# A change to a kernel

A Trainium2 kernel in Tile. Each change is traced through the code before it is run; then its result is given, and at the end why.

## The inputs

From the reference program:

~~~python
D_MODEL = 2048
BATCH = 1
SEQ = 512
DEPTH = 1
D_MIX = D_MODEL
D_FF = 4 * D_MODEL
CONV_W = 4
CHUNK = 64
EPS = 1e-6
ROPE_BASE = 10000.0
RWKV_LN_EPS = 64e-5
GDN_HEADS = 4
GDN_DK = D_MIX // 16
GDN_DV = D_MIX // 16
GDN_QK = GDN_HEADS * GDN_DK
GDN_V = GDN_HEADS * GDN_DV
GDN_PW = 2 * GDN_QK + 2 * GDN_V + 2 * GDN_HEADS
RET_HEADS = 4
RET_DV = D_MIX // 16
RET_DK = RET_DV // 2
RET_QK = RET_HEADS * RET_DK
RET_V = RET_HEADS * RET_DV
RET_PW = 2 * RET_QK + 2 * RET_V
M2_HEADS = 8
M2_HEADDIM = D_MIX // 32
M2_GROUPS = 2
M2_STATE = 128
M2_W = M2_HEADS * M2_HEADDIM
M2_BC = M2_GROUPS * M2_STATE
M2_PW = 2 * M2_W + 2 * M2_BC + M2_HEADS
RW_HEADS = 8
RW_N = D_MIX // 32
RW_W = RW_HEADS * RW_N
RW_W_LORA = 32
RW_A_LORA = 32
RW_G_LORA = 96
RW_PW = 3 * RW_W + RW_W_LORA + RW_A_LORA + RW_G_LORA
P_TOTAL = GDN_PW + RET_PW + M2_PW + RW_PW
kernel_name = 'hybrid_parallel_heads_block'
_first_inputs = setup_inputs
_narrow_inputs = setup_inputs
~~~

The reference program's inputs, by name, type and shape:

~~~text
x: float32 [1, 512, 2048]
norm1_w: float32 [1, 2048]
w_in: float32 [1, 2048, 6832]
gdn_conv_w: float32 [1, 4, 1536]
gdn_a_log: float32 [1, 4]
gdn_dt_bias: float32 [1, 4]
gdn_norm_w: float32 [1, 128]
ret_norm_w: float32 [1, 512]
m2_conv_w: float32 [1, 4, 1024]
m2_conv_b: float32 [1, 1024]
m2_a_log: float32 [1, 8]
m2_dt_bias: float32 [1, 8]
m2_d: float32 [1, 8]
m2_norm_w: float32 [1, 512]
rw_mu: float32 [1, 1696]
rw_w0: float32 [1, 512]
rw_w_up: float32 [1, 32, 512]
rw_a0: float32 [1, 512]
rw_a_up: float32 [1, 32, 512]
rw_g_up: float32 [1, 96, 512]
rw_k_k: float32 [1, 512]
rw_k_a: float32 [1, 512]
rw_r_k: float32 [1, 8, 64]
rw_ln_w: float32 [1, 512]
rw_ln_b: float32 [1, 512]
w_out: float32 [1, 2048, 2048]
norm2_w: float32 [1, 2048]
w_ffn_up: float32 [1, 2048, 8192]
w_ffn_down: float32 [1, 8192, 2048]
final_norm_w: float32 [2048]
~~~

## The kernel

This version passes the check below. Parts that the changes do not touch are left out, as marked.

~~~python
import math
from contextlib import ExitStack
import numpy as np
import concourse.bass as bass
import concourse.tile as tile
from concourse import mybir
from concourse._compat import with_exitstack
F32 = mybir.dt.float32
F32R = mybir.dt.float32r
AF = mybir.ActivationFunctionType
ALU = mybir.AluOpType
AX = mybir.AxisListType
PSUM = bass.MemoryType.PSUM
T = 512
D = 2048
DFF = 8192
EPS = 1e-6
RW_EPS = 64e-5
DECAY_C = 0.5 * math.exp(-0.5)
GDN0, RET0, M20, RW0 = 0, 2056, 3592, 5136
ORDER = [("D", 0), ("A", 0), ("D", 1), ("A", 1), ("C", 0), ("D", 2), ("A", 2), ("C", 1), ("D", 3), ("A", 3),
         ("B", 0), ("B", 1)]
QUANTUM = 4
def _blocks():
    r = lambda a, n=128: list(range(a, a + n))
    out = [r(RW0 + 1600, 96) + r(RW0 + 1568, 32),
           r(RW0 + 1536, 32) + r(GDN0 + 2048, 8) + r(M20 + 1536, 8)]
    for kind, j in ORDER:
        if kind == "D":
            out += [r(RW0 + 512 * i + 128 * j) for i in range(3)]
        elif kind == "A":
            out += [r(GDN0 + o + 128 * j) for o in (512, 0, 1024, 1536)]
        elif kind == "C":
            out += [r(M20 + 1024 + 128 * j), r(M20 + 1280 + 128 * j)]
            out += [r(M20 + o + 256 * j) for o in (512, 640, 0, 128)]
        else:
            out += [r(RET0 + 128 * j), r(RET0 + 256 + 128 * j)]
            out += [r(RET0 + o + 256 * j) for o in (512, 640, 1024, 1152)]
    return out
BLOCKS = _blocks()
NBLK = len(BLOCKS)
_P = {}
_np = 0
for _n, _w in [("mu0", 1), ("mu1", 1), ("mu", 12), ("gconv", 48), ("mconv", 32), ("mconvb", 8),
               ("w0", 4), ("a0", 4), ("kk", 4), ("ka", 4), ("rk", 4), ("lnw", 4), ("lnb", 4),
               ("gnw", 1), ("rnw", 4), ("mnw", 4), ("alog", 12), ("dtb", 12), ("md", 8)]:
    _P[_n] = (_np, _w)
    _np += _w
NPAR = _np
_C = {}
_nc = 0
for _n, _w in [("ident", 128), ("uincl", 128), ("mgt", 128), ("mstrict", 128), ("i2", 64),
               ("bones", 128), ("bswap", 128), ("rmask", 128), ("bm4", 4), ("bm8", 8), ("i16", 16),
               ("rl1", 64), ("gl1", 128),
               ("ones", 128), ("qdec", 256), ("kdec", 4), ("rdec", 2)]:
    _C[_n] = (_nc, _w)
    _nc += _w
NCON = _nc
_L = ["reset", "dmask", "cos", "sin"]
def _consts():
    c = np.zeros((128, NCON), np.float32)
    wide = np.zeros((4, 128, 512), np.float32)
    def put(n, a):
        if n in _L:
            wide[_L.index(n)] = a
            return
        o, w = _C[n]
        c[:, o:o + w] = np.broadcast_to(a, (128, w)) if np.ndim(a) < 2 else a
    p = np.arange(128)
    i, j = p[:, None], p[None, :]
    put("ident", (i == j))
    put("uincl", (i <= j))
    put("mgt", (i > j))
    put("mstrict", (i < j))
    put("i2", (i % 64) == p[None, :64])
    put("bones", (i // 64) == (j // 64))
    put("bswap", (i // 64) != (j // 64))
    s, t = i % 64, p[None, :64]
# ... lines 79 to 82 left out
    def level(r, n, b):
        cc = np.arange(n)[None, :]
        return (r // (2 * b) == cc // (2 * b)) & (r % (2 * b) >= b) & (cc % (2 * b) < b)
# ... lines 86 to 104 left out
    def put(n, a, k=0):
        o, _ = _P[n]
        a = np.asarray(a)
        if a.ndim == 1:
            a = a[:, None]
        c[:a.shape[0], o + k:o + k + a.shape[1]] = a
# ... lines 111 to 117 left out
    for n, k in [("w0", "rw_w0"), ("a0", "rw_a0"), ("kk", "rw_k_k"), ("ka", "rw_k_a"), ("rk", "rw_r_k"),
                 ("lnw", "rw_ln_w"), ("lnb", "rw_ln_b"), ("rnw", "ret_norm_w"), ("mnw", "m2_norm_w")]:
        put(n, x[k][0].reshape(4, 128).T)
    put("gnw", x["gdn_norm_w"][0])
    put("alog", np.broadcast_to(np.concatenate([x["gdn_a_log"][0], x["m2_a_log"][0]]), (128, 12)))
    put("dtb", np.broadcast_to(np.concatenate([x["gdn_dt_bias"][0], x["m2_dt_bias"][0]]), (128, 12)))
    put("md", np.broadcast_to(x["m2_d"][0], (128, 8)))
    return c
def _arrays(x):
    x = {k: np.asarray(v) for k, v in x.items()}
    w = x["w_in"][0].reshape(16, 128, -1)
    win = np.zeros((NBLK, 2, 128, 8, 128), np.float32)
    for b, cols in enumerate(BLOCKS):
        part = w[:, :, cols].reshape(2, 8, 128, len(cols)).transpose(0, 2, 1, 3)
        if len(cols) == 128:
            win[b] = part
        else:
            win[b].reshape(2, 128, 1024)[:, :, :8 * len(cols)] = part.reshape(2, 128, -1)
    wout = x["w_out"][0].reshape(8, 2, 128, 4, 512).transpose(3, 0, 2, 1, 4)
    wup = x["w_ffn_up"][0].reshape(2, 8, 128, 64, 128).transpose(3, 0, 2, 1, 4)
    wdn = x["w_ffn_down"][0].reshape(32, 2, 128, 4, 512).transpose(0, 3, 2, 1, 4)
    lora = np.zeros((128, 1024), np.float32)
    lora[:96, :512] = x["rw_g_up"][0]
    lora[96:, :512] = x["rw_a_up"][0]
    lora[:32, 512:] = x["rw_w_up"][0]
    c = np.ascontiguousarray
    return {
        "x": c(x["x"][0]),
        "norms": c(np.stack([x["norm1_w"][0], x["norm2_w"][0], x["final_norm_w"]])),
        "win": c(win.reshape(NBLK, 2, 128, 1024)),
        "wout": c(wout.reshape(4, 8, 128, 1024)),
        "wup": c(wup.reshape(64, 2, 128, 1024)),
        "wdn": c(wdn.reshape(32, 4, 128, 1024)),
        "lora": lora,
        "params": _params(x),
        "consts": _consts()[0],
        "wide": _consts()[1],
    }
class Ctx:
    pass
@with_exitstack
def tile_trunk(ctx: ExitStack, tc: tile.TileContext, ins, out):
    nc = tc.nc
    V, A, PE, G = nc.vector, nc.scalar, nc.tensor, nc.gpsimd
    pool = lambda name, bufs, **kw: ctx.enter_context(tc.tile_pool(name=name, bufs=bufs, **kw))
    cp = pool("c", 1)
    pa = pool("a", 8)
    pw = pool("w", 3)
    pd = pool("d", 1, space=bass.MemoryType.DRAM)
    mix = ExitStack()
    c2 = mix.enter_context(tc.tile_pool(name="c2", bufs=1))
    ps = mix.enter_context(tc.tile_pool(name="s", bufs=1))
    pp = pool("pp", 2, space=PSUM)
    pm = pool("pm", 6, space=PSUM)
    NS, NM = 26, 6
    S = lambda n="s", dt=F32: ps.tile([128, 512], dt, tag="s", name=n, bufs=NS)
    M = lambda n="m": ps.tile([128, 1024], F32, tag="m", name=n, bufs=NM)
    BK = lambda n="bk": pm.tile([128, 512], F32, tag="bk", name=n)
    small = lambda n, w: ps.tile([128, w], F32, tag=f"q{w}", name=n, bufs=6)
    E128 = lambda n: ps.tile([128, 128], F32, tag="e", name=n, bufs=8)
    E8 = lambda n: E128(n).rearrange("p (c j) -> p c j", c=8)
    def keep_o(m, o):
        o_tiles[m] = pd.tile([128, 512], F32, tag=f"o{m}", name=f"o{m}")
        nc.sync.dma_start(o_tiles[m], o)
    ident = cp.tile([128, 128], F32, name="ident")
    con = c2.tile([128, NCON], F32, name="con")
    par = c2.tile([128, NPAR], F32, name="par")
    wide = {}
    def C(n, a=0, w=None):
        if n in _L:
            if n not in wide:
                wide[n] = S(n)
                nc.scalar.dma_start(wide[n], ins["wide"][_L.index(n)])
            return wide[n][:, a:a + (w or 512)]
        return con[:, _C[n][0] + a:_C[n][0] + a + (w or _C[n][1])]
    Pm = lambda n, a=0, w=1: par[:, _P[n][0] + a:_P[n][0] + a + w]
    def bc(ap, shape):
        return ap.broadcast_to(shape)
    def hidden(p):
        return 8 * (p // 4) + p % 4, 8 * (p // 4) + 4 + p % 4
    EARLY = 4
    hq = [pd.tile([128, 8, 4, 256], F32, tag=f"h1_{c}", name=f"h1_{c}") for c in range(8)]
    e11 = [pd.tile([128, 256], F32, tag=f"e{p}", name=f"e{p}") for p in range(EARLY)]
    seq = [(ins["win"][b, q], 8 * len(BLOCKS[b])) for b in range(NBLK) for q in range(2)]
    seq += [(ins["wout"][n, q], 1024) for n in range(4) for q in (6, 7, 0, 1)]
    seq += 2 * [(ins["wout"][n, q], 1024) for n in range(4) for q in (4, 5, 2, 3)]
    seq += [(ins["wup"][hidden(p)[0], q], 1024) for p in range(EARLY) for q in range(2)]
    raws, halves = {}, {}
    st = {"l": 0, "s": 0, "n": 0}
    def halves_of(i, w):
        if 2 <= i < 4:
            return S("wh", F32R), S("wl", F32R)
        return new_halves()
    homes = {t: [(pw, 3)] * 3 for t in ("hi", "lo", "raw")}
    at = {t: -1 for t in homes}
    def rotating(tag, dt):
        at[tag] = (at[tag] + 1) % len(homes[tag])
        p, n = homes[tag][at[tag]]
        return p.tile([128, 1024], dt, tag=tag, name=tag, bufs=n)
    def more_buffers(tag, p, n):
        homes[tag][at[tag] + 1:at[tag] + 1] = [(p, n)] * n
    def new_halves():
        return [rotating(t, F32R) for t in ("hi", "lo")]
    def new_raw():
        return rotating("raw", F32)
    def ahead(more=0, by=V, splits=True):
        while True:
            if splits and st["s"] < min(st["l"], st["n"] + 2 + more):
                r, w = raws.pop(st["s"])
                h, l = halves_of(st["s"], w)
                A.copy(h[:, :w], r[:, :w])
                by.tensor_tensor(l[:, :w], r[:, :w], h[:, :w].bitcast(F32), op=ALU.subtract)
                halves[st["s"]] = (h, l)
                st["s"] += 1
            elif st["l"] < min(len(seq), st["n"] + 4 + more):
# ... lines 233 to 236 left out
                st["l"] += 1
            else:
                return
    def wd(c, i, j, s, q):
        return ins["wdn"][4 * c + 2 * i + q, 2 * j + s]
    sums = {}
    def add_weights():
        late = None
        for c in range(8):
            for s in range(2):
                for q in range(2):
                    for m, y in ((5, wd(c, 0, 0, s, q)), (7, wd(c, 1, 1, s, q))):
                        h = yield
                        pace = cp.tile([128, 2], F32, tag="pace", name="pace", bufs=8)
                        A.copy(pace[:, 0:1], h[:, 0:1].bitcast(F32))
                        G.tensor_tensor(pace[:, 1:2], pace[:, 0:1], mhalf[:, 0:1], op=ALU.mult)
                        d = sums[m, c, s, q] = pd.tile([128, 1024], F32, tag=f"t{m}{c}{s}{q}", name="t")
# ... lines 254 to 261 left out
    def add_one(h):
        try:
            adding.send(h)
        except StopIteration:
            pass
    def weights(more=0):
        ahead(more)
        w = halves.pop(st["n"])
        st["n"] += 1
        return w
    def split(dst_h, dst_l, src):
        A.copy(dst_h, src)
        V.tensor_tensor(dst_l, src, dst_h.bitcast(F32), op=ALU.subtract)
    mhalf = cp.tile([128, 16], F32, name="mhalf")
    phalf = cp.tile([128, 16], F32, name="phalf")
    G.memset(mhalf, -0.5)
    G.memset(phalf, 0.5)
    warm = small("warm", 2)
    A.activation(warm, mhalf[:, 0:2], AF.Tanh)
    EN = mybir.EngineType
    order = []
    def in_order(*engines):
        if order:
            order.pop().__exit__(None, None, None)
        if engines:
            order.append(tc.manual_schedule(engines=set(engines)))
            order[0].__enter__()
    in_order(EN.PE, EN.SP, EN.Activation, EN.DVE)
    xt = {}
    def load_x(t):
        xt[t] = [S(f"x{t}_{i}") for i in range(4)]
        for i in range(4):
            nc.sync.dma_start(xt[t][i], ins["x"][128 * t:128 * t + 128, 512 * i:512 * i + 512])
# ... lines 295 to 300 left out
    def rsqrt(dst, src, n):
        G.tensor_tensor(dst, src, mhalf[:, :n], op=ALU.pow)
    def squares(ss, src, i):
        A.activation(S("junk"), src, AF.Square, accum_out=ss[:, i:i + 1])
    def mean_rsqrt(src, ss=None):
        s1 = small("s1", 2)
        if ss is None:
            ss = small("ss", 4)
            for i in range(4):
                squares(ss, src[i], i)
        V.tensor_reduce(s1[:, 0:1], ss, axis=AX.X, op=ALU.add)
        V.tensor_scalar(s1[:, 0:1], s1[:, 0:1], 1.0 / D, EPS, op0=ALU.mult, op1=ALU.add)
        rsqrt(s1[:, 1:2], s1[:, 0:1], 1)
        return s1[:, 1:2]
    def norm_i(src, rs, row, dst, i):
        V.scalar_tensor_tensor(dst[i], src[i], rs, row[i], op0=ALU.mult, op1=ALU.mult)
    def norm(src, rs, row, dst):
        for i in range(4):
            norm_i(src, rs, row, dst, i)
    def norm_T(xn, ah, al, t, chunks=range(4)):
        for i in chunks:
            bk = BK()
            for k in range(4):
                PE.transpose(bk[:, 128 * k:128 * k + 128], xn[i][:, 128 * k:128 * k + 128], ident)
            c = slice(128 * t, 128 * t + 128)
            split(ah[i][:, :, c], al[i][:, :, c], bk.rearrange("p (k t) -> p k t", k=4))
    AT = lambda n: pa.tile([128, 4, 512], F32R, tag="a", name=n)
# ... lines 328 to 340 left out
    ahead(by=G)
# ... lines 342 to 350 left out
    hb, omu, oka, hn, hmd = (c2.tile([128, w], F32, name=n) for n, w in
                             (("hb", 8), ("omu", 14), ("oka", 4), ("hn", 9), ("hmd", 8)))
    def derived():
        A.mul(hb[:, 0:4], Pm("w0", 0, 4), 0.5)
        A.mul(hb[:, 4:8], Pm("a0", 0, 4), 0.5)
        V.tensor_scalar(omu, Pm("mu0", 0, 14), -1.0, 1.0, op0=ALU.mult, op1=ALU.add)
        V.tensor_scalar(oka, Pm("ka", 0, 4), -1.0, 1.0, op0=ALU.mult, op1=ALU.add)
        A.mul(hn[:, 0:5], Pm("gnw", 0, 5), 0.5)
        A.mul(hmd, Pm("md", 0, 8), 0.5)
    blk = [0]
    def proj():
        w = len(BLOCKS[blk[0]])
        blk[0] += 1
        acc = pp.tile([128, 512], F32, tag="pp", name="acc")
        n = 0
        for q in range(2):
            h, l = weights()
            for k in range(8):
# ... lines 369 to 371 left out
                for a, b in ((wh, rh), (wh, rl), (wl, rh)):
                    PE.matmul(acc[:w], a, b, start=n == 0, stop=n == 47)
                    n += 1
                    if n % QUANTUM == 0 and n < 48:
                        yield "Q"
        ahead()
# ... lines 378 to 380 left out
    def lora_proj():
        wts = [halves.pop(i) for i in range(4)]
        st["n"] = 4
        accs = [pp.tile([128, 512], F32, tag="pp", name="acc") for _ in range(2)]
        for th in range(2):
            ts = slice(256 * th, 256 * th + 256)
            for b in range(2):
                w, n = len(BLOCKS[b]), 0
                for kk in range(16):
# ... lines 390 to 393 left out
                    for x, y in ((wh, rh), (wh, rl), (wl, rh)):
                        PE.matmul(accs[b][:w, ts], x, y, start=n == 0, stop=n == 47)
                        n += 1
                for i in range(4) if th == 0 else ():
                    norm_T(xt[2 + b], ahi, alo, 2 + b, (i,))
                    if b == 0:
# ... lines 400 to 407 left out
    def shift(acc, mu, om, rows=slice(0, 128), dst=None):
        m = dst if dst is not None else S("mix")
        A.activation(m[rows], acc[rows], AF.Copy, scale=om[rows])
        V.scalar_tensor_tensor(m[rows, 1:512], acc[rows, 0:511], mu[rows], m[rows, 1:512], op0=ALU.mult, op1=ALU.add)
        return m
    keep = c2.tile([128, 4, 60], F32, name="keep")
    lx = {}
    def lora_blocks():
        b0, b1 = yield from lora_proj()
        m0 = S("m0")
        shift(b0, Pm("mu0"), omu[:, 0:1], dst=m0)
        A.activation(m0[:96], m0[:96], AF.Tanh, scale=0.5)
        V.tensor_scalar(m0[:96], m0[:96], 0.5, 0.5, op0=ALU.mult, op1=ALU.add)
        lx["m0"] = m0
        m1 = S("m1")
        shift(b1, Pm("mu1"), omu[:, 1:2], rows=slice(0, 32), dst=m1)
        A.activation(m1[:32], m1[:32], AF.Tanh)
        A.copy(m1[32:48], b1[32:48])
        lx["m1"] = m1
        yield "P"
        yield 4
        bk = BK()
        for c in range(4):
            PE.transpose(bk[:, 16 * c:16 * c + 16], m1[32:48, 128 * c:128 * c + 128], ident[32:48, 32:48])
        b3 = bk[:, 0:64].rearrange("p (c k) -> p c k", c=4)
        beta, dt, la = keep[:, :, 0:4], keep[:, :, 4:16], keep[:, :, 16:28]
        A.activation(beta, b3[:, :, 0:4], AF.Tanh, scale=0.5)
        V.tensor_scalar(beta, beta, 0.5, 0.5, op0=ALU.mult, op1=ALU.add)
        u = ps.tile([128, 6, 48], F32, tag="u6", name="u", bufs=1)
        v = lambda i: u[:, i].rearrange("p (c k) -> p c k", c=4)
        V.tensor_tensor(v(0), b3[:, :, 4:16], bc(Pm("dtb", 0, 12).unsqueeze(1), (128, 4, 12)), op=ALU.add)
        A.activation(u[:, 1], u[:, 0], AF.Abs)
        A.activation(u[:, 1], u[:, 1], AF.Exp, scale=-1.0)
        V.tensor_scalar(u[:, 2], u[:, 1], 2.0, None, op0=ALU.add)
        V.reciprocal(u[:, 2], u[:, 2])
        V.tensor_tensor(u[:, 2], u[:, 2], u[:, 1], op=ALU.mult)
        V.tensor_tensor(u[:, 3], u[:, 2], u[:, 2], op=ALU.mult)
        V.tensor_scalar(u[:, 4], u[:, 3], 2.0 / 19, None, op0=ALU.mult)
        for k in range(8, 0, -1):
            V.scalar_tensor_tensor(u[:, 4], u[:, 4], 2.0 / (2 * k + 1), u[:, 3], op0=ALU.add, op1=ALU.mult)
        V.scalar_tensor_tensor(u[:, 4], u[:, 4], 2.0, u[:, 2], op0=ALU.add, op1=ALU.mult)
        V.tensor_scalar(u[:, 5], u[:, 0], 0.0, None, op0=ALU.max)
        V.tensor_tensor(dt, v(4), v(5), op=ALU.add)
        ea = small("ea", 12)
        A.activation(ea, Pm("alog", 0, 12), AF.Exp)
        V.scalar_tensor_tensor(la, dt, -1.0, bc(ea.unsqueeze(1), (128, 4, 12)), op0=ALU.mult, op1=ALU.mult)
        lx["beta"], lx["dt"], lx["la"] = beta, dt, la
        yield 12
        lc = small("lc", 48)
        V.tensor_copy(lc.rearrange("p (c k) -> p c k", c=4), la)
        bk = BK()
        for i, m in enumerate(("uincl", "mgt", "ones")):
            PE.matmul(bk[:, 48 * i:48 * i + 48], C(m), lc, start=True, stop=True)
        ex = c2.tile([128, 3, 4, 12], F32, name="ex")
        A.activation(ex.rearrange("p a c k -> p (a c k)"), bk[:, 0:144], AF.Exp)
        lx["eg"], lx["etail"], lx["etot"] = ex[:, 0], ex[:, 1], ex[:, 2]
    def inverse_base(LT16, cnt):
        XT16 = E8("XT16")[:, :cnt]
        V.tensor_copy(XT16, bc(C("i16").unsqueeze(1), (128, cnt, 16)))
        for i in range(15, 0, -1):
            xi, tm = E8("xi")[:, :cnt], E8("xm")[:, :cnt]
            w = slice(i, 16)
            V.stream_shuffle(xi[:, :, w], XT16[:, :, w], [(p // 16) * 16 + i for p in range(32)])
            V.tensor_tensor(tm[:, :, w], xi[:, :, w], bc(LT16[:, :, i:i + 1], (128, cnt, 16 - i)), op=ALU.mult)
            V.tensor_tensor(XT16[:, :, w], XT16[:, :, w], tm[:, :, w], op=ALU.subtract)
            yield 1
        return XT16
    def rwkv(j):
        v3 = lambda q: q.rearrange("p (c t) -> p c t", c=8)
        half = (slice(0, 64), slice(64, 128))
        cols = slice(128 * j, 128 * j + 128)
        m0, m1 = lx["m0"], lx["m1"]
        r = shift((yield from proj()), Pm("mu", j), omu[:, 2 + j:3 + j])
        bk = BK()
        PE.matmul(bk, lora[0:32, 512 + 128 * j:640 + 128 * j], m1[0:32], start=True, stop=True)
        sw = S("sw")
        A.activation(sw, bk, AF.Tanh, scale=0.5, bias=hb[:, j:j + 1])
        V.tensor_scalar(sw, sw, 1.0, None, op0=ALU.add)
        cs = S("cs")
        V.tensor_tensor_scan(cs, C("reset"), sw, 0.0, ALU.mult, ALU.add)
        gn = v3(S("gn"))
        A.activation(gn, v3(cs), AF.Exp, scale=-DECAY_C)
        gi = S("gi")
        A.activation(gi, cs, AF.Exp, scale=DECAY_C)
        gc = small("gc", 8)
        V.tensor_copy(gc, gn[:, :, 63])
        k = shift((yield from proj()), Pm("mu", 4 + j), omu[:, 6 + j:7 + j])
        bk = BK()
        PE.matmul(bk, lora[96:128, cols], m0[96:128], start=True, stop=True)
        a = S("a")
        A.activation(a, bk, AF.Tanh, scale=0.5, bias=hb[:, 4 + j:5 + j])
        V.tensor_scalar(a, a, 0.5, 0.5, op0=ALU.mult, op1=ALU.add)
        kr = S("kr")
        V.tensor_scalar(kr, k, Pm("kk", j), None, op0=ALU.mult)
        sq = S("sq")
        A.activation(sq, kr, AF.Square)
        kp = S("kp")
        V.tensor_scalar(kp, a, Pm("ka", j), oka[:, j:j + 1], op0=ALU.mult, op1=ALU.add)
        V.tensor_tensor(kp, kp, k, op=ALU.mult)
        v = shift((yield from proj()), Pm("mu", 8 + j), omu[:, 10 + j:11 + j])
        yield "P"
        bk = BK()
        PE.matmul(bk, C("bswap"), sq, start=True, stop=True)
        nd = S("nd")
        V.tensor_tensor(v3(nd), v3(bk), bc(C("i2").unsqueeze(1), (128, 8, 64)), op=ALU.mult)
        n2 = small("n2", 8)
        nn2 = small("nn2", 8)
        V.tensor_reduce(n2, v3(nd), axis=AX.X, op=ALU.add)
        V.tensor_scalar(n2, n2, EPS, None, op0=ALU.add)
        V.reciprocal(n2, n2)
        V.tensor_scalar(nn2, n2, -1.0, None, op0=ALU.mult)
        rk = S("rk")
        V.scalar_tensor_tensor(rk, r, Pm("rk", j), kp, op0=ALU.mult, op1=ALU.mult)
        AR = M("AR").rearrange("p (c x t) -> p c x t", c=8, x=2)
        KB = M("KB").rearrange("p (c x t) -> p c x t", c=8, x=2)
        V.tensor_tensor(AR[:, :, 0, 1:64], v3(kr)[:, :, 1:64], gn[:, :, 0:63], op=ALU.mult)
        V.tensor_copy(AR[:, :, 0, 0], v3(kr)[:, :, 0])
        V.tensor_tensor(AR[:, :, 1], v3(r), gn, op=ALU.mult)
        V.tensor_tensor(kr, kr, a, op=ALU.mult)
        for h in range(2):
# ... lines 528 to 531 left out
        VX = [v3(S("VX0")), v3(S("VX1"))]
# ... lines 533 to 545 left out
        KT = []
# ... lines 547 to 578 left out
        XT = v3(S("XT"))
# ... lines 580 to 582 left out
        def quad(fn_l, fn_r):
            bk = v3(BK())
            for c in range(8):
                for h in range(2):
                    PE.matmul(bk[rb[h], c], fn_l(h, c), fn_r(h, c), start=True, stop=True)
            return bk
        X = v3(S("X"))
# ... lines 590 to 592 left out
        U = v3(S("U"))
# ... lines 594 to 617 left out
        Y = v3(S("Y"))
        Sx = None
        for c in range(8):
            Z = E128("Z")[:, 0:64]
# ... lines 622 to 633 left out
            V.tensor_scalar(VX[1][0:64, c], xb[0:64, 0:64], nn2[0:64, c:c + 1], None, op0=ALU.mult)
            if c < 7 and Sx is not None:
                sg = E128("sg")[:, 0:64]
                V.tensor_scalar(sg, Sx, gc[:, c:c + 1], None, op0=ALU.mult)
            yield 2
            Sn = None
            if c < 7:
                sb = BK("sb")
                for h in range(2):
                    PE.matmul(sb[half[h], 0:64], KT[h][:, c], VX[h][:, c], start=True, stop=True)
                Sn = E128("Sn")[:, 0:64]
                if Sx is None:
                    V.tensor_scalar(Sn, sb[:, 0:64], gc[:, c:c + 1], None, op0=ALU.mult)
                else:
                    V.scalar_tensor_tensor(Sn, sb[:, 0:64], gc[:, c:c + 1], sg, op0=ALU.mult, op1=ALU.add)
            yb = BK("yb")
# ... lines 650 to 656 left out
            yield 1
        mu8 = small("mu8", 8)
        V.tensor_reduce(mu8, Y, axis=AX.X, op=ALU.add)
        V.tensor_scalar(mu8, mu8, 1.0 / 64, None, op0=ALU.mult)
        V.tensor_tensor(Y, Y, bc(mu8.unsqueeze(2), (128, 8, 64)), op=ALU.subtract)
        sq = v3(S("sq"))
        A.activation(sq, Y, AF.Square)
        va = small("va", 8)
        V.tensor_reduce(va, sq, axis=AX.X, op=ALU.add)
        V.tensor_scalar(va, va, 1.0 / 64, RW_EPS, op0=ALU.mult, op1=ALU.add)
        rs = small("rs", 8)
        rsqrt(rs, va, 8)
        V.tensor_tensor(Y, Y, bc(rs.unsqueeze(2), (128, 8, 64)), op=ALU.mult)
# ... lines 670 to 683 left out
    def conv(acc, wname, blkno, bias=None):
        o = S("cv")
        w = lambda i: Pm(wname, 4 * blkno + i)
        if bias is None:
            A.activation(o, acc, AF.Copy, scale=w(3))
        else:
            A.activation(o, acc, AF.Identity, scale=w(3), bias=bias)
        for s in (1, 2, 3):
            V.scalar_tensor_tensor(o[:, s:512], acc[:, 0:512 - s], w(3 - s), o[:, s:512], op0=ALU.mult, op1=ALU.add)
        return o
    def silu2(dst, x):
        th = S("th")
        A.activation(th, x, AF.Tanh, scale=0.5)
        V.scalar_tensor_tensor(dst, th.rearrange("p (c t) -> p c t", c=4), 1.0, x.rearrange("p (c t) -> p c t", c=4),
                               op0=ALU.add, op1=ALU.mult)
    def q4(ap):
        return ap.rearrange("p (c t) -> p c t", c=4)
    def decays(k):
        lam = q4(S("lam"))
        V.tensor_tensor(lam, bc(C("mgt").unsqueeze(1), (128, 4, 128)), bc(lx["la"][:, :, k:k + 1], (128, 4, 128)), op=ALU.mult)
        return lam
    def decayT(lam):
        bk = BK()
        for c in range(4):
            PE.matmul(bk[:, 128 * c:128 * c + 128], lam[:, c], C("uincl"), start=True, stop=True)
        e = S("e")
        A.activation(e, bk, AF.Exp)
        return q4(e)
    def gdn(h):
        KQ = M("KQ").rearrange("p (c x t) -> p c x t", c=4, x=2)
# ... lines 714 to 718 left out
        V.tensor_tensor(gam, gam, bc(C("uincl").unsqueeze(1), (128, 4, 128)), op=ALU.mult)
        ge, neg, gt = small("ge", 4), small("neg", 4), small("gt", 4)
        V.tensor_copy(ge, lx["eg"][:, :, h])
        V.tensor_scalar(neg, lx["eg"][:, :, h], -1.0, None, op0=ALU.mult)
        V.tensor_copy(gt, lx["etot"][:, :, h])
        silu2(KQ[:, :, 1], conv((yield from proj()), "gconv", h))
        ssk, ssq = small("ssk", 4), small("ssq", 4)
        ek, E, rk, eq = small("ek", 4), small("E", 4), small("rk", 4), small("eq", 4)
        def four_T(src):
            bk = q4(BK())
            for c in range(4):
                PE.transpose(bk[:, c], src(c), ident)
            return bk
        def sums(bk, ss):
            jk = q4(S("jk"))
            A.activation(jk, bk, AF.Square)
            V.tensor_reduce(ss, jk, axis=AX.X, op=ALU.add)
# ... lines 736 to 750 left out
        LT, QT = q4(S("LT")), q4(S("QT"))
# ... lines 752 to 769 left out
        XT = q4(S("XT"))
# ... lines 771 to 773 left out
        def four(fn_l, fn_r):
            bk = q4(BK())
            for c in range(4):
                PE.matmul(bk[:, c], fn_l(c), fn_r(c), start=True, stop=True)
            return bk
        X = q4(S("X"))
# ... lines 780 to 782 left out
        U = q4(S("U"))
# ... lines 784 to 820 left out
        O = q4(S("O"))
        Sx = None
        for c in range(4):
            if Sx is None:
                R = vs[:, c]
            else:
                zb = BK("zb")
                PE.matmul(zb[:, :128], KQ[:, c, 0], Sx, start=True, stop=True)
                R = E128("R")
                V.scalar_tensor_tensor(R, zb[:, :128], neg[:, c:c + 1], vs[:, c], op0=ALU.mult, op1=ALU.add)
                qb = BK("qb")
                PE.matmul(qb[:, :128], KQ[:, c, 1], Sx, start=True, stop=True)
                oi = E128("oi")
                A.activation(oi, qb[:, :128], AF.Copy, scale=ge[:, c:c + 1])
                yield 1
            xb = BK("xb")
            PE.matmul(xb[:, :128], XT[:, c], R, start=True, stop=True)
            Yc = E128("Yc")
            V.tensor_scalar(Yc, xb[:, :128], E[:, c:c + 1], None, op0=ALU.mult)
            yield 2
            Sn = None
            if c < 3:
                sb = BK("sb")
                PE.matmul(sb[:, :128], kt[:, c], Yc, start=True, stop=True)
                Sn = E128("Sn")
                if Sx is None:
                    V.tensor_copy(Sn, sb[:, :128])
                else:
                    V.scalar_tensor_tensor(Sn, Sx, gt[:, c:c + 1], sb[:, :128], op0=ALU.mult, op1=ALU.add)
            yb = BK("yb")
            PE.matmul(yb[:, :128], QT[:, c], Yc, start=True, stop=True)
            if Sx is None:
                A.copy(O[:, c], yb[:, :128])
            else:
                V.tensor_tensor(O[:, c], yb[:, :128], oi, op=ALU.add)
            Sx = Sn
            yield 1
        sq = q4(S("sq"))
        A.activation(sq, O, AF.Square)
        va, rs = small("va", 4), small("rs", 4)
        V.tensor_reduce(va, sq, axis=AX.X, op=ALU.add)
        V.scalar_tensor_tensor(va, va, 1.0 / 128, eq, op0=ALU.mult, op1=ALU.add)
# ... lines 863 to 869 left out
    def tposes(dst, src):
        bk = q4(BK())
        for c in range(4):
            PE.transpose(bk[:, c], src[:, 128 * c:128 * c + 128], ident)
        if dst is not None:
            A.copy(dst, bk)
        return bk
    def ssd(g):
# ... lines 878 to 909 left out
        dt8 = ps.tile([128, 4, 4], F32, tag="dt8", name="dt8", bufs=2)
# ... lines 911 to 931 left out
        H = None
        for c in range(4):
            if H is not None:
                qb = BK("qb")
                PE.matmul(qb[:, 0:256], C2[:, 128 * c:128 * c + 128], H, start=True, stop=True)
                oi = ps.tile([128, 256], F32, tag="oi2", name="oi2", bufs=2)
# ... lines 938 to 940 left out
            if c < 3:
                sb = BK("sb")
                PE.matmul(sb[:, 0:256], Bt[:, c], xd[:, c], start=True, stop=True)
                Hn = ps.tile([128, 256], F32, tag="H", name="H", bufs=2)
                if H is None:
                    A.copy(Hn, sb[:, 0:256])
                else:
                    V.tensor_tensor(Hn.rearrange("p (h v) -> p h v", h=4), H.rearrange("p (h v) -> p h v", h=4),
                                    bc(lx["etot"][:, c, 4 + 4 * g:8 + 4 * g].unsqueeze(2), (128, 4, 64)), op=ALU.mult)
                    V.tensor_tensor(Hn, Hn, sb[:, 0:256], op=ALU.add)
                H = Hn
                yield 2
        V.tensor_tensor(y, y, zs, op=ALU.mult)
        va, rs = small("va", 4), small("rs", 4)
        for c in range(4):
            sq = S("sq")
# ... lines 957 to 969 left out
    def ret(j):
        swap = [i ^ 1 for i in range(32)]
        def rot(acc):
            q = S("rq")
            A.copy(q, acc)
            r = S("rr")
            V.tensor_tensor(r, q, C("cos"), op=ALU.mult)
            V.stream_shuffle(q, q, swap)
            V.tensor_tensor(q, q, C("sin"), op=ALU.mult)
            V.tensor_tensor(r, r, q, op=ALU.add)
            return r
# ... lines 981 to 992 left out
        vt = [q4(S("vt0")), q4(S("vt1"))]
        PT = [q4(S("PT0")), q4(S("PT1"))]
        def scores(hh):
            bk = q4(BK())
            for c in range(4):
                PE.matmul(bk[:, c], kr[half[hh], c], qr[half[hh], c], start=True, stop=True)
            V.tensor_tensor(PT[hh], bk, bc(C("dmask", 128 * (2 * j + hh), 128).unsqueeze(1), (128, 4, 128)), op=ALU.mult)
        A.copy(v1, (yield from proj()))
        tposes(vt[0], v0)
        scores(0)
        zg = [S("zg0"), S("zg1")]
        silu2(q4(zg[0]), (yield from proj()))
        tposes(vt[1], v1)
        scores(1)
        sb = q4(BK("sb"))
        R = q4(S("R"))
        for hh in range(2):
            for c in range(3):
                PE.matmul(sb[half[hh], c], kd[:, c, hh], vt[hh][:, c], start=True, stop=True)
        V.tensor_copy(R[:, 0], sb[:, 0])
        for c in (1, 2):
            V.scalar_tensor_tensor(R[:, c], R[:, c - 1], C("rdec", j, 1), sb[:, c], op0=ALU.mult, op1=ALU.add)
        silu2(q4(zg[1]), (yield from proj()))
        yield "P"
        ocs = []
        for hh in range(2):
            ob = q4(BK("ob"))
            for c in range(4):
                PE.matmul(ob[:, c], PT[hh][:, c], vt[hh][:, c], start=True, stop=c == 0)
                if c > 0:
                    PE.matmul(ob[:, c], qd[half[hh], c], R[half[hh], c - 1], start=False, stop=True)
            mu4, va, rs = small("mu4", 4), small("va", 4), small("rs", 4)
            V.tensor_reduce(mu4, ob, axis=AX.X, op=ALU.add)
            V.tensor_scalar(mu4, mu4, 1.0 / 128, None, op0=ALU.mult)
            oc = q4(S("oc"))
            V.tensor_tensor(oc, ob, bc(mu4.unsqueeze(2), (128, 4, 128)), op=ALU.subtract)
            sq = q4(S("sq"))
            A.activation(sq, oc, AF.Square)
            V.tensor_reduce(va, sq, axis=AX.X, op=ALU.add)
            V.tensor_scalar(va, va, 1.0 / 128, EPS, op0=ALU.mult, op1=ALU.add)
            rsqrt(rs, va, 4)
            V.tensor_tensor(oc, oc, bc(rs.unsqueeze(2), (128, 4, 128)), op=ALU.mult)
            ocs.append(oc)
            yield 3
        yield 8
        for hh in range(2):
            bk = q4(BK())
            for c in range(4):
                PE.transpose(bk[:, c], ocs[hh][:, c], ident)
            o = S("oB")
            V.scalar_tensor_tensor(q4(o), bk, hn[:, 1 + 2 * j + hh:2 + 2 * j + hh], q4(zg[hh]), op0=ALU.mult, op1=ALU.mult)
            keep_o(4 + 2 * j + hh, o)
    units = {"D": rwkv, "A": gdn, "C": ssd, "B": ret}
    active = []
    def tick():
        for a in list(active):
            a[1] -= 1
            while a[1] <= 0:
                w = next(a[0], None)
                if w is None:
                    active.remove(a)
                    break
                a[1] = w
    def run(gen):
        for v in gen:
            if v == "P":
                active.append([gen, 1])
                return
            tick()
    def og_load(g):
        ol = []
        for i in range(4):
            ol.append(S("ol"))
            nc.scalar.dma_start(ol[i], o_tiles[4 * g + i])
        return ol
    run(lora_blocks())
    ols = {}
    for kind, j in ORDER:
        if (kind, j) == ORDER[-1]:
            ols = {g: og_load(g) for g in (3, 0)}
        run(units[kind](j))
    groups = {}
    def og(g, ol):
        hi, lo = AT(f"oh{g}"), AT(f"ol{g}")
        groups[g] = [(hi[:, i], lo[:, i]) for i in range(4)]
        for i in range(4):
            split(*groups[g][i], ol[i])
    def wout(accs, order, ts=range(4)):
        last = len(order) * 2 - 1
        for qi in range(len(order) * 2):
            h, l = weights()
            grp = groups[order[qi // 2]]
            for acc, t in zip(accs, ts):
                tt = slice(128 * t, 128 * t + 128)
                for k in range(2):
                    gh, gl = grp[2 * (qi % 2) + k]
                    ws = slice(512 * k, 512 * k + 512)
                    PE.matmul(acc, gh[:, tt], h[:, ws], start=qi == 0 and k == 0, stop=False)
                    PE.matmul(acc, gl[:, tt], h[:, ws], start=False, stop=False)
                yield "Q"
            for acc, t in zip(accs, ts):
                tt = slice(128 * t, 128 * t + 128)
                for k in range(2):
                    gh, gl = grp[2 * (qi % 2) + k]
                    ws = slice(512 * k, 512 * k + 512)
                    PE.matmul(acc, gh[:, tt], l[:, ws], start=False, stop=qi == last and k == 1)
    def wout_add(accs, n, ts=range(4)):
        for acc, t in zip(accs, ts):
            V.tensor_tensor(ht[t][n], ht[t][n], acc, op=ALU.add)
    for g in (3, 0):
        og(g, ols[g])
    accs = [BK("wo") for _ in range(4)]
    for _ in wout(accs, (3, 0)):
        tick()
    while active:
        tick()
    in_order()
    mix.close()
    w4 = ctx.enter_context(tc.tile_pool(name="w4", bufs=1, reuse_waits="tile"))
    for t in homes:
        more_buffers(t, w4, 1)
    early = ExitStack()
    pf = early.enter_context(tc.tile_pool(name="f", bufs=1, reuse_waits="tile"))
    outs = ExitStack()
    po = outs.enter_context(tc.tile_pool(name="og", bufs=1, reuse_waits="tile", side="right"))
    S = lambda n="s", dt=F32: pf.tile([128, 512], dt, tag="s", name=n, bufs=2)
    R = lambda n: pf.tile([128, 512], F32, tag="n", name=n, bufs=4)
    small = lambda n, w: pf.tile([128, w], F32, tag=f"q{w}", name=n, bufs=6)
    ht = [[pf.tile([128, 512], F32, tag="h", name=f"h{t}_{n}", bufs=16) for n in range(4)] for t in range(4)]
    HT = lambda n: po.tile([128, 512], F32R, tag="h1", name=n, bufs=16)
    hr = [[pd.tile([128, 512], F32, tag=f"hr{t}_{n}", name=f"hr{t}_{n}") for n in range(4)] for t in range(4)]
    def load_h(n, t):
        nc.sync.dma_start(ht[t][n], ins["x"][128 * t:128 * t + 128, 512 * n:512 * n + 512])
    nrow2 = [R(f"n2w{i}") for i in range(4)]
    todo = []
    def step():
        while todo:
            todo[0][1] -= 1
            if todo[0][1] > 0:
                return
            w = next(todo[0][0], None)
            if w is not None:
                todo[0][1] = w
                return
            todo.pop(0)
# ... lines 1138 to 1162 left out
    for n in range(1, 4):
        accs = [pp.tile([128, 512], F32, tag="pp", name="acc") if n == 1 and t < 2 else BK("wo") for t in range(4)]
# ... lines 1165 to 1169 left out
    def operand(name, tile_):
        opnd[name] = [tile_(f"{name}{x}").rearrange("p a t -> p (a t)").rearrange("p (k t) -> p k t", k=8) for x in "hl"]
    def turn(name, src, tt, c):
        bk = BK()
        for k in range(4):
            PE.transpose(bk[:, 128 * k:128 * k + 128], src[:, 128 * k:128 * k + 128], ident)
        hi, lo = (x[:, 4 * c:4 * c + 4, 128 * tt:128 * tt + 128] for x in opnd[name])
        split(hi, lo, bk.rearrange("p (k t) -> p k t", k=4))
    def spill(t):
        for n in range(4):
            G.dma_start(hr[t][n], ht[t][n])
    def norm_first(t, ss):
        rs = mean_rsqrt(None, ss)
        spill(t)
        yield 1
        for i in range(4):
            norm_i(ht[t], rs, nrow2, ht[t], i)
            yield 1
        for i in range(4):
            turn(("a11", "a12")[i // 2], ht[t][i], t, i % 2)
            yield 1
    def norm_second(ss):
# ... lines 1192 to 1206 left out
        ready.add("s1")
        s2 = {p: S("s2") if p in pairs[:2] else a11[p] for p in pairs}
        for p in pairs[2:]:
            V.tensor_tensor(a21[p], a11[p], a21[p], op=ALU.subtract)
# ... lines 1211 to 1228 left out
    def pass2(th):
        ts = (2 * th, 2 * th + 1)
        ss = [small("ss", 4) for _ in ts]
        for n in range(4):
            accs = [BK("wo") for _ in ts]
            for _ in wout(accs, (2, 1), ts):
                step()
            wout_add(accs, n, ts)
            for t in ts:
                squares(ss[t % 2], ht[t][n], n)
        return ss
    PROD = {1: "a11", 2: "a12", 3: "s4", 4: "a22", 5: "s1", 6: "s2", 7: "s3"}
    units = [(p, m) for p in range(32) for m in (((1, 2) if p >= EARLY else ()) + (5, 6, 7, 3, 4))]
    rw, uh, bank = {}, {}, {}
    def load_pair(p):
        for b, (f, q) in (("11", (0, 0)), ("21", (0, 1)), ("12", (1, 0)), ("22", (1, 1))):
            rw[p, b] = new_raw() if (p == 0) or b == "21" else RW("raw2")
            nc.sync.dma_start(rw[p, b], ins["wup"][hidden(p)[f], q])
    def prepare(u):
        if u >= len(units):
            return
        p, m = units[u]
        a, b = {1: ("11", None), 5: ("11", "12"), 6: ("11", "22"), 3: ("22", None),
                7: ("12", "22"), 2: ("21", None), 4: ("11", "21")}[m]
        r = rw[p, a]
        if b:
            V.tensor_tensor(r, r, rw[p, b], op=ALU.add)
        h, l = uh[u] = new_halves()
        A.copy(h, r)
        V.tensor_tensor(l, r, h.bitcast(F32), op=ALU.subtract)
    def product(acc, m, h, l, between=None):
        rh, rl = opnd[PROD[m]]
        for k in range(8):
            wh, wl = h[:, 128 * k:128 * k + 128], l[:, 128 * k:128 * k + 128]
            PE.matmul(acc, wh, rh[:, k], start=k == 0, stop=False)
            PE.matmul(acc, wh, rl[:, k], start=False, stop=False)
            PE.matmul(acc, wl, rh[:, k], start=False, stop=k == 7)
            if between:
                between()
    def xbank(p):
        if p < EARLY:
            if p % 2 == 0:
                bank["e"] = pp.tile([128, 512], F32, tag="pp", name="x")
            return bank["e"][:, 256 * (p % 2):256 * (p % 2) + 256]
        return pp.tile([128, 512], F32, tag="pp", name="x")[:, 0:256]
# ... lines 1274 to 1279 left out
    ss = pass2(1)
    while todo:
        step()
    outs.close()
    pu2 = ExitStack()
    po = pu2.enter_context(tc.tile_pool(name="op", bufs=1, reuse_waits="tile", side="right"))
    OT = lambda n: po.tile([128, 4, 512], F32R, tag="op", name=n, bufs=6)
# ... lines 1287 to 1290 left out
    X = {}
    ct0 = cp.tile([128, 512], F32, name="ct0")
    for j in range(2 * EARLY):
# ... lines 1294 to 1299 left out
        if m == 1:
# ... lines 1301 to 1303 left out
            A.copy(c11, X[p])
        else:
            z = BK("z")[:, 0:256]
            product(z, 2, h, l, step)
# ... lines 1308 to 1311 left out
    DPROD = {1: 2, 2: 1, 3: 0, 4: 4, 5: 6, 6: 7, 7: 5}
    DORD = [(1, 5, 6, 3, 2, 4, 7)] * 7 + [(1, 5, 6, 3, 2, 7, 4)]
    SUM = {6: (5, 3), 4: (5, 2)}
    USES = {1: 1, 5: 3, 3: 2, 2: 2, 7: 1}
    dseq, dslab, dh, dop, dr = [], {}, {}, {}, {}
    for c in range(8):
        for s in range(2):
            for j, m in enumerate(DORD[c]):
                if c == 0 and s == 0 and j > 2:
                    dseq.append(("x", 0, m))
                for i in range(2):
                    dslab[c, s, m, i] = len(dslab)
                    dseq.append(("w", c, s, m, i))
                k = 7 * s + j - 8
                if c < 7 and k >= 0:
                    dseq.append(("x", c + 1, DORD[c + 1][k]))
                if c > 0 and s == 0 and j == 0:
                    dseq.append(("x", c, DORD[c][6]))
    ds = {"l": 0, "s": 0, "w": 0}
    ring = []
    def first_operand(j):
        e = ("x", 0, DORD[0][j])
        if e not in dr:
            dr[e] = RW("raw2")
            nc.sync.dma_start(dr[e], hq[0][:, DPROD[e[2]]].rearrange("p k t -> p (k t)"))
        else:
            both = AT("x").rearrange("p a t -> p (a t)")
            dop[e[1:]] = both[:, :1024], both[:, 1024:]
            split(*dop[e[1:]], dr[e])
    def down_load():
# ... lines 1342 to 1344 left out
        if e[0] == "w":
            _, c, s, m, i = e
            m = SUM[m][1] if m in SUM else m
            e = ("w", c, s, m, i)
        if e in dr:
            ds["l"] += 1
            return True
        n = len(homes["raw"])
        if len(ring) >= n and ring[-n][0] > 0:
            return False
        if e[0] == "x":
            src, uses = hq[e[1]][:, DPROD[e[2]]].rearrange("p k t -> p (k t)"), 1
        else:
            src = sums[m, c, s, i] if m in (5, 7) else wd(c, m != 1, m == 3, s, i)
            uses = USES[m]
        r = new_raw()
# ... lines 1361 to 1365 left out
    def down_ahead(i):
        while ds["s"] < len(dseq):
            e = dseq[ds["s"]]
            if e[0] == "w" and dslab[e[1:]] > i + 3:
                break
            while ds["l"] <= ds["s"]:
                assert down_load()
            if e[0] == "x":
                both = AT("x").rearrange("p a t -> p (a t)")
                h, l = dop[e[1:]] = both[:, :1024], both[:, 1024:]
            else:
                h, l = dh[e[1:]] = new_halves()
            if e[0] == "w" and e[3] in SUM:
                _, c, s, m, q = e
                r, other = (dr["w", c, s, x, q] for x in SUM[m])
                V.tensor_tensor(r[1], r[1], other[1], op=ALU.add)
                other[0] -= 1
            else:
                r = dr[e]
            A.copy(h, r[1])
            V.tensor_tensor(l, r[1], h.bitcast(F32), op=ALU.subtract)
            r[0] -= 1
            ds["s"] += 1
        while ds["l"] < ds["s"] + 5 and down_load():
            pass
    post, cts = [], {}
    def combine(p, m, acc):
        if p not in cts:
            cts[p] = pu.tile([128, 8, 256], F32, tag="ct", name="ct", bufs=2)
# ... lines 1395 to 1399 left out
        elif m == 2:
            x = cts[p, 2] = pu.tile([128, 256], F32, tag="c11", name="c11", bufs=2)
# ... lines 1402 to 1406 left out
        elif m == 7:
            V.tensor_tensor(ct[:, 3], ct[:, 0], acc, op=ALU.add)
            V.tensor_tensor(ct[:, 1:5:3], bc(ct[:, 5:6], (128, 2, 256)), ct[:, 0:4:3], op=ALU.subtract)
            if p < EARLY:
                nc.sync.dma_start(ct[:, 2], e11[p])
            else:
                A.activation(ct[:, 2], cts[p, 2], AF.Relu)
                A.activation(ct[:, 2], ct[:, 2], AF.Square)
        elif m == 3:
            V.tensor_tensor(ct[:, 1], ct[:, 1], acc, op=ALU.add)
            A.activation(ct[:, 1:5:3], ct[:, 1:5:3], AF.Relu)
            A.activation(ct[:, 1:5:3], ct[:, 1:5:3], AF.Square)
        else:
            V.tensor_tensor(ct[:, 3], ct[:, 3], acc, op=ALU.add)
            A.activation(ct[:, 3], ct[:, 3], AF.Relu)
# ... lines 1422 to 1426 left out
    for u, (p, m) in enumerate(units):
        if u < 3:
            while todo and not (u < 2 and ("s1", "s2")[u] in ready):
                step()
        if u == 2:
            early.close()
            mid = ExitStack()
            pu = mid.enter_context(tc.tile_pool(name="u", bufs=1, reuse_waits="tile"))
            RW = lambda n: pu.tile([128, 1024], F32, tag="r2", name=n, bufs=6)
            load_pair(1)
            load_pair(2)
        prepare(u + 3)
        if u > 2 and u + 4 < len(units) and units[u + 4][0] != units[u + 3][0] and units[u + 3][0] < 30:
            load_pair(units[u + 3][0] + 2)
        left = len(units) - u
        if left in (9, 8, 7):
            first_operand(9 - left)
# ... lines 1444 to 1451 left out
        post.append((p, m, acc))
        while u > 1 and post:
            combine(*post.pop(0))
    in_order(EN.PE, EN.Pool)
    mid.close()
    pu2.close()
    pg = ctx.enter_context(tc.tile_pool(name="g", bufs=1, reuse_waits="tile"))
    more_buffers("raw", pg, 6)
    S = lambda n="s", dt=F32: pg.tile([128, 512], dt, tag="s", name=n, bufs=2)
    small = lambda n, w: pg.tile([128, w], F32, tag=f"q{w}", name=n, bufs=6)
    kept = {(m, s, t): pg.tile([128, 512], F32, tag="m", name=f"m{m}", bufs=16)
            for s in range(2) for m in (1, 5, 6, 7) for t in range(2)}
    ht = [[pg.tile([128, 512], F32, tag="h", name=f"h{t}_{n}", bufs=16) for n in range(4)] for t in range(4)]
# ... lines 1465 to 1467 left out
    def down(c, s, m, i, accs):
        down_ahead(dslab[c, s, m, i])
        h, l = dh.pop((c, s, m, i))
        hi, lo = dop[c, m]
        for t in range(2):
            for k in range(2):
                kk = 2 * i + k
                ws = slice(512 * k, 512 * k + 512)
                xh, xl = (x[:, 256 * kk + 128 * t:256 * kk + 128 * t + 128] for x in (hi, lo))
                PE.matmul(accs[t], xh, h[:, ws], start=kk == 0, stop=False)
                PE.matmul(accs[t], xh, l[:, ws], start=False, stop=False)
                PE.matmul(accs[t], xl, h[:, ws], start=False, stop=kk == 3)
    add = lambda x, y: V.tensor_tensor(x, x, y, op=ALU.add)
    sub = lambda x, y: V.tensor_tensor(x, x, y, op=ALU.subtract)
    for c in range(7):
        for s in range(2):
            for m in DORD[c]:
# ... lines 1485 to 1487 left out
                for t in range(2):
                    if m in (2, 3, 4):
                        x = ht[t + 2 * (m == 4)][s + 2 * (m == 3)]
                    else:
                        x = kept[m, s, t]
                    if c == 0 and m in (1, 5, 6, 7):
                        A.copy(x, accs[t])
                    else:
                        add(x, accs[t])
    fw = AT("fw").bitcast(F32)
    frow = [fw[:, i] for i in range(4)]
    for i in range(4):
        nc.gpsimd.dma_start(frow[i], ins["norms"][2:3, 512 * i:512 * i + 512].broadcast_to([128, 512]))
    fss = [small("fss", 4) for _ in range(4)]
    def finish(t, n):
        squares(fss[t], ht[t][n], n)
        V.tensor_tensor(ht[t][n], ht[t][n], frow[n], op=ALU.mult)
    def write(t):
        s1 = small("s1", 2)
        V.tensor_reduce(s1[:, 0:1], fss[t], axis=AX.X, op=ALU.add)
        V.tensor_scalar(s1[:, 0:1], s1[:, 0:1], 1.0 / D, EPS, op0=ALU.mult, op1=ALU.add)
        rsqrt(s1[:, 1:2], s1[:, 0:1], 1)
        for i in range(4):
            if i % 2:
                A.activation(ht[t][i], ht[t][i], AF.Copy, scale=s1[:, 1:2])
            else:
                V.tensor_scalar(ht[t][i], ht[t][i], s1[:, 1:2], None, op0=ALU.mult)
            (nc.sync, nc.scalar)[i % 2].dma_start(out[0, 128 * t:128 * t + 128, 512 * i:512 * i + 512], ht[t][i])
    c = 7
    for s in range(2):
        for m in DORD[c]:
# ... lines 1519 to 1521 left out
            for t in range(2):
# ... lines 1523 to 1535 left out
                elif m == 7:
# ... lines 1537 to 1540 left out
                    finish(2 + t, 2 + s)
                else:
                    u, n = t + 2 * (m == 4), s + 2 * (m == 3)
                    add(ht[u][n], accs[t])
                    finish(u, n)
                    if s == 1 and m in (2, 4):
                        write(u)
    in_order()
def kernel(**inputs):
# ... lines 1550 to 1553 left out
    for name, a in _arrays(inputs).items():
        arrays[f"in_{name}_dram"] = a
        ins[name] = nc.dram_tensor(f"in_{name}_dram", a.shape, mybir.dt.from_np(a.dtype), kind="ExternalInput").ap()
    out = nc.dram_tensor("out_0_dram", (1, T, D), F32, kind="ExternalOutput").ap()
# ... lines 1558 to 1562 left out
~~~

## The check

Each version is built for the chip and then run in the instruction-level simulator with its race detector on. The run must end, and the outputs must be finite and agree with the reference within bounds. A version can fail by a data race, a semaphore race, a deadlock, NaN or inf, wrong values, a read of memory that it has not written, or a refusal by the build. The simulator fills memory that was never written with NaN and refuses most reads of bytes that still belong to an earlier tile. Tile gives a tile its slot at its first write; tiles of one tag take their slots in the order in which the code first writes them, while other ready work may be reordered; a deadlock over slots is found when the kernel is built. The race detector takes semaphore waits and drains, with what follows from them, as order. Queue order serves between TensorE's matmuls and transposes, except in the row-tile case below; on another engine it does not order a compute instruction's write after an earlier compute instruction's read, whatever the distance. It also counts as data races, when nothing orders them, two engines on one PSUM bank and 32-partition quadrant, reads included; two matmuls from different row tiles of one tiling mode into one bank and quadrant; and two Pool instructions in which different Q7 cores both read or both write the same 16 partitions, the cores being counted from each operand's start partition. A wait on an engine's compute instruction covers its earlier compute instructions. Most reads of SBUF or PSUM bytes last written under another tensor's name are refused, padding included.

## Change 1, to the kernel above

~~~diff
--- before.py
+++ after.py
@@ -21,6 +21,7 @@
 ORDER = [("D", 0), ("A", 0), ("D", 1), ("A", 1), ("C", 0), ("D", 2), ("A", 2), ("C", 1), ("D", 3), ("A", 3),
          ("B", 0), ("B", 1)]
 QUANTUM = 4
+GRID = 2
 def _blocks():
     r = lambda a, n=128: list(range(a, a + n))
     out = [r(RW0 + 1600, 96) + r(RW0 + 1568, 32),
@@ -169,12 +170,12 @@
     ps = mix.enter_context(tc.tile_pool(name="s", bufs=1))
     pp = pool("pp", 2, space=PSUM)
     pm = pool("pm", 6, space=PSUM)
-    NS, NM = 26, 6
+    NS, NM = 24, 8
     S = lambda n="s", dt=F32: ps.tile([128, 512], dt, tag="s", name=n, bufs=NS)
     M = lambda n="m": ps.tile([128, 1024], F32, tag="m", name=n, bufs=NM)
     BK = lambda n="bk": pm.tile([128, 512], F32, tag="bk", name=n)
-    small = lambda n, w: ps.tile([128, w], F32, tag=f"q{w}", name=n, bufs=6)
-    E128 = lambda n: ps.tile([128, 128], F32, tag="e", name=n, bufs=8)
+    small = lambda n, w: ps.tile([128, w], F32, tag=f"q{w}", name=n, bufs=10)
+    E128 = lambda n: ps.tile([128, 128], F32, tag="e", name=n, bufs=10)
     E8 = lambda n: E128(n).rearrange("p (c j) -> p c j", c=8)
     def keep_o(m, o):
         o_tiles[m] = pd.tile([128, 512], F32, tag=f"o{m}", name=f"o{m}")
@@ -470,7 +471,7 @@
             V.stream_shuffle(xi[:, :, w], XT16[:, :, w], [(p // 16) * 16 + i for p in range(32)])
             V.tensor_tensor(tm[:, :, w], xi[:, :, w], bc(LT16[:, :, i:i + 1], (128, cnt, 16 - i)), op=ALU.mult)
             V.tensor_tensor(XT16[:, :, w], XT16[:, :, w], tm[:, :, w], op=ALU.subtract)
-            yield 1
+            yield 1.0
         return XT16
     def rwkv(j):
         v3 = lambda q: q.rearrange("p (c t) -> p c t", c=8)
@@ -1044,17 +1045,23 @@
             keep_o(4 + 2 * j + hh, o)
     units = {"D": rwkv, "A": gdn, "C": ssd, "B": ret}
     active = []
+    beat = [0]
     def tick():
+        beat[0] += 1
         for a in list(active):
             a[1] -= 1
-            while a[1] <= 0:
+            while a[1] <= 0 and (isinstance(a[1], float) or beat[0] % GRID == 0):
                 w = next(a[0], None)
                 if w is None:
                     active.remove(a)
                     break
                 a[1] = w
-    def run(gen):
+    def run(gen, hook=None):
+        quanta = 0
         for v in gen:
+            quanta += 1
+            if hook and quanta == 24:
+                hook()
             if v == "P":
                 active.append([gen, 1])
                 return
@@ -1068,9 +1075,8 @@
     run(lora_blocks())
     ols = {}
     for kind, j in ORDER:
-        if (kind, j) == ORDER[-1]:
-            ols = {g: og_load(g) for g in (3, 0)}
-        run(units[kind](j))
+        last = (kind, j) == ORDER[-1]
+        run(units[kind](j), (lambda: ols.update({g: og_load(g) for g in (3, 0)})) if last else None)
     groups = {}
     def og(g, ol):
         hi, lo = AT(f"oh{g}"), AT(f"ol{g}")
~~~

### Trace

1. The diff, hunk by hunk.
   - `GRID = 2` is a Python constant.
   - `NS, NM = 24, 8`: tag "s" goes from 26 to 24 slots of 2048 B, tag "m" from 6 to 8 slots of 4096 B.
   - `small` goes from 6 to 10 bufs on each `q{w}` tag; `E128` goes from 8 to 10 bufs of 512 B on tag "e".
   - `yield 1.0` replaces `yield 1` in `inverse_base`, a pace value only.
   - `tick` gains `beat` and steps int-paced tails only on even beats.
   - `run` gains `hook`, called on the 24th value yielded.
   - The `og_load` of groups 3 and 0 (eight S tiles, `o_tiles[12..15]` and `[0..3]`) moves from before B1 to inside it.
   - No shape, index, PSUM bufs or instruction body is altered; emission order is.

2. Does the new `tick` terminate, and does it handle both kinds of pace? A tail enters as `[gen, 1]`, an int. On an odd beat it goes to 0 and the guard fails; on the next, even beat it goes to -1 and the body runs. After `a[1] = w` with w = 1 the loop ends. With 1.0, one decrement gives 0.0, still a float, so it steps on any beat. Thus an int 1 takes two ticks, 2 takes two, 3 takes four, 8 takes eight, and 1.0 takes one. At the end `while active: tick()` still advances `beat` every call, so every tail drains. Before "P", `run` ignores the value, so a float there is harmless.

3. Do tails publish what later units read? `lora_blocks` leaves at "P", then has `yield 4` and `yield 12`. First step by tick 2, second near tick 6, third near tick 18. D0 gives 3 projections; each yields at n = 4, 8, ..., 44, which is 11 quanta in the printed lines, so at least 33 ticks. `lx["la"]` and `lx["eg"]` exist before `gdn(0)` begins. D0 itself reads only `lx["m0"]` and `lx["m1"]`, set before "P".

4. Does the hook fire, and at a point where its sources exist? B1 has six projections, at least 66 quanta, so quantum 24 falls before B1's "P". `ols` is filled before `og(g, ols[g])`. By the printed yields D3's tail gets A3 (44) + B0 (66) + 24 ticks = 134; A3's tail gets 66 + 24 = 90. By the same count the old call point gave 110 and 66.
   The rwkv scan's printed yields cost 2 + 2 ticks per chunk, 32 for eight chunks, formerly 24. The gdn scan costs 4 ticks for c = 0 and 6 for the other three, 22. The 15 inverse steps keep one tick each. By the printed yields about 87 ticks for D3's remaining pieces and 53 for A3's are left for the yields in the omitted lines. A `KeyError` from a missing `o_tiles` entry does not appear. The DRAM tile carries the dependency from `nc.sync.dma_start(o_tiles[m], o)` to the `nc.scalar` load, with a semaphore, as the Trainium skill's DMA page requires for a DMA that reads what another wrote.

5. Could the moved `nc.scalar.dma_start` jam while waiting for slots? It needs eight S slots. B0's tail does its first `ocs` by tick 2, the next some 4 later, then the 3 and the 8, ending near tick 18. So at quantum 24 B0's `vt`, `PT`, `zg`, `R` and `ocs` have had their last readers emitted. Live then: eight `ol`, `dmask` and perhaps `cos` and `sin`, and B1's few operands (`qr`, `qd`). Later: eight `ol`, `dmask`, two `vt`, two `PT`, two `zg`, `R`, two `ocs`, `qd`, one `sq`: about 20 of 24. Formerly the eight loads came while B0's tail held its tiles, so the move removes a peak; this is what the smaller NS leans on. Whether `kd` is an S or an M tile is in left-out lines of `ret`.

6. Is 24 enough in the middle? Slower int steps keep D and A tails alive longer. D0's tail, by the printed yields 15 + 32 plus its other steps, spans A0's projections and at least part of D1's. While D1 projects, D1 may hold `r`, `gn`, `gi`, `k`, `a`, `kr`, `sq`, `kp`, `v`. D0 by then is scanning, with the earlier of its tiles (`sw`, `cs`, `gi`, `kr`) past their last use; A0 holds several of `LT`, `QT`, `XT`, `X`, `U`, `O`. The sum approaches the limit, and its exact value depends on left-out bodies (lines 528 to 617, 736 to 820). The start-up peak, 16 x tiles plus four `wh`/`wl` tiles and `junk`, is 21 if all coexist; the norm rows' home is left out. This one remains open, a slot cycle being the form it would take.

7. Tags "m", "e" and "q": printed are AR and KB for a D unit, KQ for an A unit. By those, two D tails and two A units are 6 of 8; the left-out lines may hold more. For "e": a rwkv scan holds `Sx`, `sg`, `Sn` and `Z`; a gdn scan `Sx`, `oi`, `Yc`; an inverse XT16, xi, xm; ten cover one of each. `rk`, `eq`, `E` and the other q4 statistics live over the longer gdn tail, and go from 6 to 10 slots. These enlargements answer the longer tails.

8. Space: growth is 2·4096 − 2·2048 = 4096, plus 2·512 = 1024, plus 4·(32 + 32 + 32 + 64 + 192) = 1408: 6528 B.
   Printed sum: `cp` 512 + 64 + 64 + 256 + 2048 = 2944; "a" 65536; "w" 36864; `c2` 6304 + 704 + 224 + 960 + 576 = 8768; `ps` 49152 + 32768 + 3520 + 5120 + 1152 + 128 + 2048 + 2048 = 95936. Total 210048 B. The Trainium skill's SBUF page gives about 208 KiB usable, about 212,800 B, so about 2,800 B remain. The tile `lora` (1024 columns, 4096 B) is allocated in left-out lines. As an "m" tile it is already counted; in `c2` it would exceed the figure by about 1,300 B. The total cannot be closed from print.

9. Races: can the new interleaving place two engines on one PSUM bank? `BK` tiles are separate banks, six of them, and printed code reads each before its next yield, so interleaving at yields adds no longer PSUM lifetime. Tile orders slot reuse and same-bank access by two engines. No row-tile pairing within a bank is altered, because each quad is emitted between yields. `rsqrt` on Pool writes per-tile statistics under Tile's waits. No new operand appears.

10. Weighing. The arithmetic of every unit is unchanged; only emission order and slot counts move. Ranked risks: a slot cycle on tag "s" with 24 slots and longer tails, then an SBUF overflow if `lora` sits in `c2`. Neither is shown by printed lines. The riskiest new access is the `og_load` read of `o_tiles` at quantum 24 of B1, closed by the ticks already spent on A3 and D3 and by the tile dependency. The forecast is a pass, with deadlock the likeliest alternative.

Verdict before the run: it passes the check (chance of passing: 66 in 100).

### Result

The version passed the check.

## Why change 1 passed

A near version deadlocked:

~~~text
DeadlockException: Deadlock detected!
Tile rk_2473 (needed by I-2488, InstTensorTensor from kernel.py::744) is waiting for a slot of tag 'q4' of pool 's' (bufs=6); all of that tag's slots are held by E_2472, ek_2471, eq_1170, ge_2265, gt_2267, neg_2266.
Tile hi_2725 (needed by I-2727, InstTensorCopy from kernel.py::229) is waiting for a slot of tag 'hi' (without tag= or offset=, a tile's tag is its name) of pool 'w' (bufs=3); all of that tag's slots are held by hi_2435, hi_2571, hi_2632.
[cut]
~~~

From that version to this one:

~~~diff
--- before.py
+++ after.py
@@ -171,10 +171,10 @@
     pp = pool("pp", 2, space=PSUM)
     pm = pool("pm", 6, space=PSUM)
-    NS, NM = 22, 9
+    NS, NM = 24, 8
     S = lambda n="s", dt=F32: ps.tile([128, 512], dt, tag="s", name=n, bufs=NS)
     M = lambda n="m": ps.tile([128, 1024], F32, tag="m", name=n, bufs=NM)
     BK = lambda n="bk": pm.tile([128, 512], F32, tag="bk", name=n)
-    small = lambda n, w: ps.tile([128, w], F32, tag=f"q{w}", name=n, bufs=6)
-    E128 = lambda n: ps.tile([128, 128], F32, tag="e", name=n, bufs=8)
+    small = lambda n, w: ps.tile([128, w], F32, tag=f"q{w}", name=n, bufs=10)
+    E128 = lambda n: ps.tile([128, 128], F32, tag="e", name=n, bufs=10)
     E8 = lambda n: E128(n).rearrange("p (c j) -> p c j", c=8)
     def keep_o(m, o):
~~~

The place that broke in the near version was tag `q4`. A gdn head's `eq` is allocated before the chunk scan (its first write is in left-out lines) and last read in `V.scalar_tensor_tensor(va, va, 1.0 / 128, eq, op0=ALU.mult, op1=ALU.add)`, after the whole chunk scan. `GRID = 2` makes int-paced steps wait for an even beat, so an older head's tail is likelier to be unfinished when the next head allocates its statistics.

The near version kept `bufs=6` in `small`. Its message shows the six slots held by `eq_1170` of an older head and by `ge_2265`, `neg_2266`, `gt_2267`, `ek_2471`, `E_2472` of a newer one, with `rk_2473` waiting. Before its scan one gdn head makes `ge`, `neg`, `gt`, `ssk`, `ssq`, `ek`, `E`, `rk`, `eq`; five of them (`ge`, `neg`, `gt`, `E`, `eq`) are read in the printed scan or after it. At the wait the newer head holds `ge`, `neg`, `gt`, `ek`, `E` and asks for `rk` as its sixth, so one leftover `eq` is enough to block. The older head's release likely stands behind the waiting instruction; the printed part of the message does not show that edge.

The line that prevents this is `small = lambda n, w: ps.tile([128, w], F32, tag=f"q{w}", name=n, bufs=10)`. The `E128` and `NS, NM` changes came in the same step; that they were needed too is not run. The rule comes from the message: a tile waits while all slots of its tag are held.

On a chip. No chip run of this version is shown, and a pass in the simulator leaves that open.

The trace in hindsight. The forecast was right, but the trace ranked the wrong tag first. Step 7 decided it: it named `rk`, `eq`, `E` as living over the longer tail and going from 6 to 10 slots, without counting them. Step 6 and step 10 put the slot cycle on tag "s", resting on left-out bodies; the near version's printed waits are on `q4` and `hi`, and `hi` keeps its three slots in the version that passed. Step 7 also counts `rk` as living over the tail, which no printed line shows, and leaves the gdn scan's `Sn` out of tag "e": `Sx`, `oi`, `Yc` and `Sn` are live together, so its own sum would be eleven against ten slots.

Step 9 is false in "printed code reads each before its next yield": the `accs` from `BK("wo")` stay live across the `yield "Q"` of `wout`. Step 4 is low in 134 and 90: each projection yields once more in a left-out line, 12 times in all, and `hook()` runs before the `tick()` of quantum 24, so the counts are 143 and 95, which does not change its conclusion.

The pass settles the doubts on tag "s" and on space: the build found room, so the `lora` overflow does not occur. Step 8 rested on left-out lines there. The passing version has neither fault.

To carry over. When a change slows the pace of interleaved generator tails, count per tag the tiles that one unit holds at once plus those an unfinished older unit still holds, and compare with `bufs`, small statistics tags included.
